# A change to a kernel

A Trainium2 kernel in Tile. Each change is traced through the code before it is run; then its result is given, and at the end why.

## The inputs

From the reference program:

~~~python
D_MODEL = 1024
BATCH = 1
SEQ = 256
DEPTH = 2
CHUNK = 64
Q_BLOCK = 128
ROPE_THETA = 500000.0
HEAD_DIM = 64
MLA_HEADS = 8
DIFF_HEADS = 4
FOX_HEADS = 4
D_MIX = (MLA_HEADS + DIFF_HEADS + FOX_HEADS) * HEAD_DIM
MLA_Q_RANK = 384
MLA_KV_RANK = 256
MLA_NOPE = 64
MLA_ROPE = 32
MLA_V = HEAD_DIM
DIFF_QK = HEAD_DIM // 2
DIFF_V = HEAD_DIM
DIFF_ROT = DIFF_QK // 4
DIFF_W = DIFF_HEADS * HEAD_DIM
FOX_W = FOX_HEADS * HEAD_DIM
IN_SPLITS = (MLA_Q_RANK, MLA_KV_RANK, MLA_ROPE,
             DIFF_W, DIFF_W, DIFF_W,
             FOX_W, FOX_W, FOX_W, FOX_HEADS)
IN_COLS = MLA_Q_RANK + MLA_KV_RANK + MLA_ROPE + 3 * DIFF_W + 3 * FOX_W + FOX_HEADS
N_EXPERTS = 16
N_GROUPS = 4
GROUP_SIZE = N_EXPERTS // N_GROUPS
TOP_K = 2
D_EXPERT = 512
DEEPNORM_ALPHA = (2 * DEPTH) ** 0.25
DEEPNORM_BETA = (8 * DEPTH) ** -0.25
LN_EPS = 1e-5
RMS_EPS = 1e-6
NEG_INF = -1e30
F32 = jnp.float32
DEPTH_2 = 1
QBLK = 128
EPS = 1e-6
REC_HEADS = 4
REC_DK = 128
REC_DV = 128
ATT_HEADS = 8
def setup_inputs(seed=0):
    out = dict(first_inputs(seed))
    for name, value in second_inputs(seed + 1).items():
        if name != "x":
            out[name + "_2"] = value
    return out
def setup_inputs(seed=0):
    import zlib
    import numpy as np
    out = dict(_drawn_inputs(seed))
    spreads = {}
    factors = {'mla_q_norm_g': 8.0,
     'mla_kv_norm_g': 3.451,
     'diff_lam_k1': 3.684,
     'diff_subln_g': 2.792,
     'norm1_g_2': 3.137,
     'norm2_g_2': 5.682,
     'lb_logits_2': 6.311,
     'rec_out_g_2': 8.0,
     'q_norm_g_2': 8.0,
     'k_norm_g_2': 8.0,
     'idx_k_norm_g_2': 3.944,
     'idx_k_norm_b_2': 5.08,
     'attn_out_g_2': 8.0,
     'b_rg_2': 6.687,
     'b_re_2': 8.0}
    for name, (base, spread) in spreads.items():
        noise = np.random.default_rng([zlib.crc32(name.encode()), seed]).standard_normal(out[name].shape)
        drawn = base * np.exp(spread * noise) if base else spread * noise
        out[name] = jnp.asarray(drawn.astype(out[name].dtype))
    for name, factor in factors.items():
        out[name] = (out[name] * factor).astype(out[name].dtype)
    return out
~~~

## The kernel

This version passes the check below. Parts that the changes do not touch are left out, as marked.

~~~python
import math
from contextlib import ExitStack
import numpy as np
import concourse.bass as bass
import concourse.tile as tile
from concourse import mybir
from concourse._compat import with_exitstack
F32 = mybir.dt.float32
F32R = mybir.dt.float32r
BF = mybir.dt.bfloat16
I32 = mybir.dt.int32
U8 = mybir.dt.uint8
AF = mybir.ActivationFunctionType
ALU = mybir.AluOpType
AX = mybir.AxisListType
S = 256
RING = 1024
D = 1024
P = 128
ALPHA = 4 ** 0.25
NEG = -1e30
PI2 = 2 * math.pi
TABLES = "natural_log_exp_and_others"
WPOOL = 3
# ... lines 25 to 39 stand in the diff
LEVELS = (1, 2, 4, 8, 16, 32, 64)
HALVES = (slice(0, P), slice(P, 3 * P))
# ... lines 42 to 48 stand in the diff
        en = ctx.enter_context
        self.cp = en(tc.tile_pool(name="cp", bufs=1))
        self.wp = en(tc.tile_pool(name="wp", bufs=self.NW))
        self.rp = en(tc.tile_pool(name="rp", bufs=self.NR))
        self.bp = en(tc.tile_pool(name="bp", bufs=self.NB))
        self.mp = en(tc.tile_pool(name="mp", bufs=2))
        self.sp = en(tc.tile_pool(name="sp", bufs=2))
        self.pp = en(tc.tile_pool(name="pp", bufs=2, space=bass.MemoryType.PSUM))
        self.dp = en(tc.tile_pool(name="dp", bufs=1, space=bass.MemoryType.DRAM))
        en(tc.manual_schedule())
        self.flip = 0
    def ps(self, name, tag):
        return self.pp.tile([P, 512], F32, name=name, tag=tag)
# ... lines 62 to 68 stand in the diff
        return self.mp.tile(shape, dt, name=name, tag="m1", bufs=6)
    def r4(self, name):
        return self.rp.tile([P, 4, S], F32, name=name, tag="r")
    def scratch(self, name):
        tile, o = self.m1([P, S], name), [0]
        def cut(shape):
            n = math.prod(shape)
            v = tile[:, o[0]:o[0] + n]
            o[0] += n
            if len(shape) == 2:
                v = v.rearrange("p (a b) -> p a b", a=shape[0])
            elif len(shape) == 3:
                v = v.rearrange("p (a b c) -> p a b c", a=shape[0], b=shape[1])
            return v
        return cut
    def dbg(self, name, ap):
        if name in self.dbg_aps:
            self.nc.sync.dma_start(self.dbg_aps[name], ap)
    def wload(self, src, shape, name, pool="w"):
        if pool in "24":
            w = (self.m2 if pool == "2" else self.m4)([P] + list(shape), name)
        else:
            w = {"w": self.wp, "r": self.rp, "b": self.bp}[pool].tile([P] + list(shape), F32, name=name, tag=pool)
        self.nc.sync.dma_start(w, src)
        return w
    def evac(self, out, in_, scale=None, bias=None, eng=None):
        nc = self.nc
        if eng is None:
            eng = "av"[self.flip % 2]
            self.flip += 1
        if eng == "a":
            if bias is not None:
                nc.scalar.activation(out, in_, AF.Identity, bias=bias, scale=1.0 if scale is None else scale)
            else:
                nc.scalar.activation(out, in_, AF.Copy, scale=1.0 if scale is None else scale)
        else:
            if scale is None and bias is None:
                nc.vector.tensor_copy(out, in_)
            elif bias is None:
                nc.vector.tensor_scalar(out, in_, scale, None, op0=ALU.mult)
            else:
                nc.vector.tensor_scalar(out, in_, scale, bias, op0=ALU.mult, op1=ALU.add)
    def loads(self):
        nc, A, cp = self.nc, self.A, self.cp
        xv = A["x"][0].rearrange("(i p) d -> i p d", p=P)
        self.x_in = [self.m4([P, D], f"x_in{i}") for i in range(2)]
        c = self.c = {}
        def pack(name, lay):
            t = cp.tile([P, sum(w for _, w in lay)], F32, name=name)
            nc.scalar.dma_start(t, A[name])
            o = 0
            for k, w in lay:
                c[k] = t[:, o:o + w]
                o += w
        pack("pk0", PACK0)
        for i in range(2):
            nc.sync.dma_start(self.x_in[i], xv[i])
        self.pos_i = self.m1([P, S], "pos_i", I32)
        nc.scalar.dma_start(self.pos_i, A["posb"])
        pack("pk1", PACK1)
        self.masks = self.m2([P, 384], "masks")
        nc.scalar.dma_start(self.masks, A["k_masks"])
        self.lam = self.m1([P, 256], "lam")
# ... lines 132 to 178 left out
    def rope_tables(self):
        nc, c = self.nc, self.c
        rot = self.r4("rot")
        for j, n in enumerate(("m", "d")):
            a, s = self.ang.pop(j)
# ... lines 184 to 192 left out
    def rope_again(self):
# ... lines 194 to 196 left out
        for j, n in enumerate(("Cm", "Sm", "Cd", "Sd")):
# ... lines 198 to 202 left out
        pr = t([2, 2, 32])
# ... lines 204 to 213 left out
    def ln_scale(self, st, eng):
        nc, sp = self.nc, self.sp
        mv = sp.tile([P, 2], F32, name="mv")
        nc.vector.bn_aggr(mv, st)
# ... lines 218 to 233 left out
    def to_T(self, xn, hT, g, b, i, tag="t"):
        nc = self.nc
        for k4 in range(2):
            pt = self.ps("pt", tag)
            for k in range(4):
                nc.tensor.transpose(pt[:, k * P:(k + 1) * P], xn[:, 4 * k4 + k, :], self.c["ident"])
            for k in range(4):
                kk = 4 * k4 + k
                self.evac(hT[:, kk, i * P:(i + 1) * P], pt[:, k * P:(k + 1) * P], g[:, kk:kk + 1], b[:, kk:kk + 1],
                          "av"[k4])
    def ln_in(self):
# ... lines 245 to 248 left out
        for i in range(2):
            x = self.x_in[i].rearrange("p (j f) -> p j f", j=2)
            st = self.stats()
            for j in range(2):
                self.nc.vector.bn_stats(st[:, j, :], x[:, j, :])
            self.ln_apply([x[:, j, :] for j in range(2)], self.ln_scale(st, "p"), xn[:, i])
# ... lines 255 to 263 left out
    def rstd_bc(self, pss, n, name):
        nc = self.nc
        t = self.m1([P, pss.shape[1]], name)
# ... lines 267 to 269 left out
    def proj(self, ps, w, hT, c0, m, nk=8):
        for k in range(nk):
            self.nc.tensor.matmul(ps, w[:, k, c0:c0 + m], hT[:, k, :], start=(k == 0), stop=(k == nk - 1))
    def hl_tile(self, x, parts, i):
        nc = self.nc
        hi, lo = parts
        t = slice(i * P, (i + 1) * P)
        for j in range(2):
            k = slice(4 * j, 4 * j + 4)
# ... lines 279 to 284 left out
    def wahead(self, upto, eng=None):
        nc = self.nc
        while self.wi < min(upto, len(self.wq)):
            n, w, h = self.wq[self.wi]
            src = w[:, 2 * h:2 * h + 2, :]
            wr = self.rp.tile([P, 2, 2, w.shape[2]], F32R, name="wr", tag="r")
# ... lines 291 to 295 left out
    def quarters(self, n, eng=None):
        for h in range(4):
            j = [t[0::2] for t in self.wq].index((n, h))
            self.wahead(j + AHEAD, eng)
            wr = self.wparts.pop((n, h))
# ... lines 301 to 303 left out
    def proj3(self, n, parts, outs, eng=None, tok=False):
        xs = parts
        for q in self.quarters(n, eng):
# ... lines 307 to 310 left out
            for ps, c0, m, first in outs:
                j = 0
                for a, b in ((0, 0), (0, 1), (1, 0)):
                    for k in range(2):
                        w, x = ws[a][:, k, :], xs[b][:, 2 * h + k, :]
                        l, r = (x, w) if tok else (w, x)
                        self.nc.tensor.matmul(ps, l[:, c0:c0 + m], r, start=first and h == 0 and j == 0,
                                              stop=h == 3 and j == 5, skip_group_check=True)
# ... lines 319 to 321 left out
    def spill(self, hT, i, scale, name, eng=None, tag="t"):
        t = self.m4([P, D], "xs")
# ... lines 324 to 327 left out
    def unspill(self, ds, name):
        x = self.big([P, 2, D], name)
        for i, d in enumerate(ds):
# ... lines 331 to 346 left out
    def scores(self, ps, q, k, mask):
        nc = self.nc
        nc.tensor.matmul(ps[:, 0:P], q[:, 0:P], k[:, 0:P], start=True, stop=False, skip_group_check=True)
        nc.tensor.matmul(ps[:, P:3 * P], q[:, P:S], k, start=False, stop=mask is None, skip_group_check=True)
        if mask is not None and mask.shape[1] == P:
            nc.tensor.matmul(ps.rearrange("p (a b) -> p a b", a=2)[:, :, 0:P], self.c["identb"],
                             mask[:, None, :].to_broadcast([P, 2, P]), start=False, stop=True, skip_group_check=True)
        elif mask is not None:
            nc.tensor.matmul(ps[:, 0:384], self.c["identb"], mask, start=False, stop=True, skip_group_check=True)
    def softmax(self, sc, E):
        nc, sp = self.nc, self.sp
        nm = sp.tile([P, 2], F32, name="nm2", bufs=4)
        sm = sp.tile([P, 2], F32, name="sm2", bufs=4)
        for i, s in enumerate(HALVES):
            nc.vector.reduce_max(nm[:, i:i + 1], sc[:, s], axis=AX.X, negate=True)
            nc.scalar.activation(E[:, s], sc[:, s], AF.Exp, bias=nm[:, i:i + 1], accum_out=sm[:, i:i + 1])
        r = sp.tile([P, 2], F32, name="r2", bufs=4)
# ... lines 364 to 376 left out
    def pv(self, po, heads):
        for j in range(2):
            for e, (PT, *v) in enumerate(heads):
                o = po[64 * e:64 * e + 64, :]
                rhs, out = ((PT[:, 0:256], o[:, 0:256]), (PT[:, 256:384], o[:, 128:256]))[j]
                self.nc.tensor.matmul(out, v[j], rhs, start=(j == 0), stop=(j == 1), skip_group_check=True)
    def pipe(self, units, filler, per=1.0, ext=0, lag=2):
        n = len(units)
        due = 0.0
        for t in range(n + lag + 2):
# ... lines 387 to 393 left out
            for st, lg in ((3, lag + 2), (1, lag), (2, lag + 1)):
                u = t - lg
                if 0 <= u < n and units[u][st] is not None:
                    units[u][st]()
    def units(self, nheads, q, k, mask, v, finish, soft=None, norm=None):
        st = {}
        def mk(g):
            def fS():
                ps = self.ps("s", "s")
                self.scores(ps, q(g), k(g), mask)
                E = st["E", g] = self.m2([P, 384], "E")
# ... lines 405 to 408 left out
            def fT():
                st["PT", g] = self.transp(st.pop(("E", g)))
            def fV():
                po = self.ps("po", "o")
                self.pv(po, [(st.pop(("PT", h)), v(h, 0), v(h, 1)) for h in (g - 1, g)])
                st["f"] = finish(g // 2, po)
            def fN():
                norm(g // 2, st["f"])
# ... lines 417 to 431 left out
    def to_tok(self, hT, x, i, scale, eng=None, tag="t"):
        v = x.rearrange("t (q k) -> t k q", k=8)
        for k4 in range(2):
            pt = self.ps("pxt", tag)
            for k in range(4):
                self.nc.tensor.transpose(pt[:, k * P:(k + 1) * P], hT[:, 4 * k4 + k, i * P:(i + 1) * P],
                                         self.c["ident"])
            self.evac(v[:, 4 * k4:4 * k4 + 4, :], pt.rearrange("t (k q) -> t k q", k=4), scale, eng=eng)
    def out_mm(self, acc, oT, w, i, n, c0, c1):
        for cc in range(c0, c1):
            self.nc.tensor.matmul(acc, oT[:, cc, i * P:(i + 1) * P], w[cc][:, n * 512:(n + 1) * 512],
                                  start=(cc == 0), stop=(cc == 7), skip_group_check=True)
    def mixer_loads(self, l):
# ... lines 445 to 447 left out
        order = []
        for n, w in WIN_TILES:
            order.append((n, pw[:, o:o + 8 * w].rearrange("p (k f) -> p k f", k=8), [8, w]))
            o += 8 * w
        uq = self.A["p_uq"][l]
        order[3:3] = [("uqn", uq[:, :1536].rearrange("p (k f) -> p k f", k=3), [3, 512]),
                      ("uqr", uq[:, 1536:].rearrange("p (k f) -> p k f", k=3), [3, 256]),
                      ("ukv", self.A["p_ukv"][l].rearrange("p (k f) -> p k f", k=2), [2, 1024])]
        for n, src, shape in order:
            W[n] = self.wload(src, shape, "w_" + n)
# ... lines 458 to 468 left out
    def mixer(self, l, hT, parts, W, ada, mid, tr, load):
# ... lines 470 to 531 left out
        def fox_cum():
            QKf = fox["QKf"] = self.big([P, 2, 4, S], "QKf")
            pcu = self.ps("pcu", "a")
            for h in range(4):
                nc.tensor.matmul(pcu[32 * h:32 * h + 32, :S], c["ident"][r4, 32 + h:33 + h].to_broadcast([4, 32]), ffs[r4],
                                 start=True, stop=True, tile_position=(32, 32 * h), skip_group_check=True)
# ... lines 538 to 540 left out
            for h in range(4):
                q = slice(h * 32, (h + 1) * 32)
                nc.gpsimd.tensor_scalar(QKf[64:96, 0, h, :], cum[q], au[q, 0:1], au[q, 1:2], op0=ALU.mult, op1=ALU.add)
                nc.gpsimd.tensor_scalar(QKf[64:96, 1, h, :], cum[q], au[q, 2:3], au[q, 3:4], op0=ALU.mult, op1=ALU.add)
        def fox_qk(n, t, sc):
            pd = self.ps("pfq", "a")
            yield from self.proj3(n, parts, [(pd[:, j * S:(j + 1) * S], j * P, P, j == 0) for j in range(2)])
            for j in range(4):
                h = slice(j % 2 * 64, j % 2 * 64 + 64)
# ... lines 550 to 554 left out
        def filler():
# ... lines 556 to 558 left out
            for step in FILL[l]:
# ... lines 560 to 563 left out
                elif step == "c":
                    fox_cum()
                    yield
                elif step == "a":
                    W["ada"] += self.ada_loads(ADA_MX[l][ADA_1[l]:])
                elif step in "123456789":
                    load(int(step))
                elif step == "x":
                    xt.append(self.unspill(xd, "xres"))
                    W["wo"] += self.out_loads(self.A["p_w_out"][l], OUT[0][0], OUT[0][2])
                elif step == "A":
                    next(ada, None)
                    yield
                else:
                    i = "op".index(step)
# ... lines 579 to 585 left out
        r4 = slice(32, 36)
# ... lines 587 to 602 left out
            pr = self.ps("pr", "o")
# ... lines 604 to 608 left out
        for hp in range(4):
# ... lines 610 to 617 left out
            if hp in KMC:
                j = KMC.index(hp)
# ... lines 620 to 622 left out
        vm = self.m4([P, 2, 8, 64], "vm")
# ... lines 624 to 636 left out
        def mkd(u):
            hh, t = divmod(u, 2)
            hp, g = divmod(u, 4)
            def fS():
                ps = self.ps("sd", "s")
                q = slice(32 * g, 32 * g + 32)
# ... lines 643 to 678 left out
        st = self.stats()
        for n in range(2):
            self.add_stats(xt, acc[0][n], 0, n, st)
        self.ln_rest(xt, 0, self.ln_scale(st, "p"), xn)
        st = self.stats()
        for n in range(2):
            a = acc[1][n] if acc[1] else self.ps("pout", "s")
            self.out_mm(a, oT, wo, 1, n, cc[1], 8)
            self.add_stats(xt, a, 1, n, st)
        sc = self.ln_scale(st, "p")
# ... lines 689 to 691 left out
    def stats(self):
        return self.sp.tile([P, 2, 6], F32, name="st", bufs=3)
    def add_stats(self, xt, a, i, n, st):
        h = xt[:, i, n * 512:(n + 1) * 512]
        self.nc.vector.tensor_add(h, h, a)
        self.nc.vector.bn_stats(st[:, n, :], h)
    def ln_rest(self, xt, i, sc, xn, eng="av"):
        self.ln_apply([xt[:, i, n * 512:(n + 1) * 512] for n in range(2)], sc, xn[:, i], eng)
    def split(self, xn, parts, i):
        nc = self.nc
        hi, lo = parts
        nc.scalar.activation(hi[:, i], xn[:, i], AF.Copy)
        nc.gpsimd.tensor_tensor(lo[:, i], xn[:, i], hi[:, i].bitcast(F32), op=ALU.subtract)
    def router_mm(self, hT, w, n, pr, i):
        for k in range(8):
            self.nc.tensor.matmul(pr[:, i * n:(i + 1) * n], hT[:, k, i * P:(i + 1) * P], w[:, k, :],
                                  start=(k == 0), stop=(k == 7))
    def router1(self, pr):
        nc, c, sp = self.nc, self.c, self.sp
        t = self.scratch("r_s")
        sc = t([2, 16])
        nc.scalar.activation(sc, pr[:, :32].rearrange("p (i e) -> p i e", i=2), AF.Exp, scale=-1.0)
        nc.vector.tensor_scalar(sc, sc, 1.0, None, op0=ALU.add)
        nc.vector.reciprocal(sc, sc)
        bi = t([2, 16])
        nc.vector.tensor_tensor(bi, sc, c["rb"][:, None, :].to_broadcast([P, 2, 16]), op=ALU.add)
        b8 = bi.rearrange("p i (g j) -> p (i g) j", g=4)
        hi, sm, gs = t([8, 2]), t([8, 3]), t([8])
        nc.vector.tensor_tensor(hi, b8[:, :, 0:2], b8[:, :, 2:4], op=ALU.max)
        nc.vector.tensor_tensor(sm[:, :, 0:2], b8[:, :, 0:2], b8[:, :, 2:4], op=ALU.add)
        nc.vector.tensor_tensor(sm[:, :, 2], hi[:, :, 0], hi[:, :, 1], op=ALU.add)
        nc.vector.reduce_max(gs, sm, axis=AX.X)
        mask, _ = self.pick(gs.rearrange("p (i g) -> p i g", i=2), bi, t)
        def gates():
            g = bi
            nc.vector.tensor_tensor(g, sc, mask, op=ALU.mult)
            s = t([2])
            nc.vector.reduce_sum(s, g, axis=AX.X)
            nc.vector.reciprocal(s, s)
            nc.vector.tensor_tensor(g, g, s[:, :, None].to_broadcast([P, 2, 16]), op=ALU.mult)
            return g
        return mask, gates
    def ranks(self, x, gt, ge, rk):
        nc = self.nc
        a = x[:, :, None, :].to_broadcast([P, 2, 4, 4])
        b = x[:, :, :, None].to_broadcast([P, 2, 4, 4])
        nc.vector.tensor_tensor(gt, a, b, op=ALU.is_gt)
        nc.vector.tensor_tensor(ge, a, b, op=ALU.is_ge)
        nc.vector.copy_predicated(gt, self.c["tri4"][:, None].to_broadcast([P, 2, 4, 4]), ge)
        nc.vector.reduce_sum(rk, gt, axis=AX.X)
        return rk
    def pick(self, gs, val, t):
        nc, c, sp = self.nc, self.c, self.sp
        gt, ge = t([2, 4, 4]), t([2, 4, 4])
        rg = self.ranks(gs, gt, ge, t([2, 4]))
        ing = t([2, 4])
        nc.gpsimd.tensor_scalar(ing, rg, 0.5, 1.5, op0=ALU.is_lt, op1=ALU.mult)
        tmp, xs = t([2, 4, 4]), t([2, 4])
        nc.vector.scalar_tensor_tensor(tmp.rearrange("p i g j -> p (i g) j"),
                                       rg.rearrange("p i g -> p (i g)")[:, :, None].to_broadcast([P, 8, 4]), 0.5,
                                       val.rearrange("p i (g j) -> p (i g) j", g=4), op0=ALU.is_lt, op1=ALU.mult)
        nc.vector.reduce_sum(xs, tmp.rearrange("p i g j -> p i j g"), axis=AX.X)
        rk = self.ranks(xs, gt, ge, t([2, 4]))
        mask = sp.tile([P, 2, 16], BF, name="p_mask", bufs=1)
        nc.vector.tensor_tensor(mask.rearrange("p i (g j) -> p i g j", g=4),
                                rk[:, :, None, :].to_broadcast([P, 2, 4, 4]),
                                ing[:, :, :, None].to_broadcast([P, 2, 4, 4]), op=ALU.is_lt)
        return mask, xs
    def moe_loads(self, W, SEQ, late):
        order = [x for pr in range(7) for x in ((pr, 0), (pr, 1), (pr - 1, 2)) if x[0] >= 0]
        order += [(6, 2), (7, 0), (7, 1), (7, 2)]
        seq = [(pr, n, e, h) for pr, n in order for h in range(2) for e in range(2)]
        jobs = list(range(len(seq)))
        if late:
            jobs.insert(late[1], jobs.pop(late[0]))
        w, srcs = {}, {}
        def load(upto):
            if isinstance(upto, tuple):
                upto = 4 * order.index(upto) + 4
            for j in jobs[len(w):max(upto, len(w))]:
                pr, n, e, h = seq[j]
                src = W(2 * pr + e)[n]
                if n < 2:
                    src, m, name = src.rearrange("(p k) f -> p k f", k=8)[:, 4 * h:4 * h + 4, :], 4, "we"
                else:
                    src, m, name = src.rearrange("(c p) f -> p c f", p=P)[:, 2 * h:2 * h + 2, :], 2, "wd"
                t, k = [], 0
                for pool in PARTS.get(SEQ[j], SEQ[j]):
                    d = k + m // {"w": 1, "b": 1, "r": 2, "4": 2, "2": 4}[pool]
                    srcs[j] = src[:, k:d, :]
                    t.append(self.wload(srcs[j], [d - k, src.shape[2]], name, pool))
                    k = d
                w[seq[j]] = [x[:, k, :] for x in t for k in range(x.shape[1])]
                srcs[j] = t[-1], srcs[j]
        def lend():
            js = [j for j in range(16) if SEQ[j] == "w"][-2:]
            return [x for j in js for x in w[seq[j]]], [srcs[j] for j in js]
        def use(pr, n):
            return [w[pr, n, e, 0] + w[pr, n, e, 1] for e in range(2)]
        return load, use, lend
    def moe(self, blk, loads, parts, g, b, mask, gates_fn, W, yacc, colscale, last, fill=iter(())):
        nc, c, sp = self.nc, self.c, self.sp
        hi, lo = parts
        pp = self.ps("ppos", "o")
        nc.tensor.matmul(pp[:, 0:16], c["tri"], mask[:, 0, :], start=True, stop=True)
        nc.tensor.matmul(pp[:, 16:32], c["onesb"], mask[:, 0, :], start=True, stop=False)
        nc.tensor.matmul(pp[:, 16:32], c["tri"], mask[:, 1, :], start=False, stop=True)
        po1 = sp.tile([P, 2, 16], F32, name="m_po", bufs=1)
        nc.vector.tensor_tensor(po1, pp[:, :32].rearrange("p (i e) -> p i e", i=2), mask, op=ALU.mult)
        Gq, xT = {}, {}
        def onehot(q):
            G = Gq[q] = self.m2([P, 2, 4, 64], "G", F32R)
            for i in range(2):
                nc.vector.tensor_tensor(
                    G[:, i], c["it1"][:, None, 0:64].to_broadcast([P, 4, 64]),
                    po1[:, i, 4 * q:4 * q + 4][:, :, None].to_broadcast([P, 4, 64]), op=ALU.is_equal)
        def gather(q):
            x = xT[q] = self.big([P, 8, 256], "xT")
            for k in range(8):
                pg = self.ps("pg", "st"[k % 2])
                n = 0
                for i in range(2):
                    for part in (hi, lo):
                        nc.tensor.matmul(pg[:, :256], part[:, i, k, :], Gq[q][:, i].rearrange("p e s -> p (e s)"),
                                         start=(n == 0), stop=(n == 3))
                        n += 1
                self.evac(x[:, k, :], pg[:, :256], g[:, k:k + 1], b[:, k:k + 1], "av"[k % 2])
        onehot(0)
        pc = self.ps("pcnt", "o")
        nc.tensor.matmul(pc[0:1, 0:16], c["onesb"][:, 0:1], mask[:, 0, :], start=True, stop=False)
        nc.tensor.matmul(pc[0:1, 0:16], c["onesb"][:, 0:1], mask[:, 1, :], start=False, stop=True)
        cnt = sp.tile([1, 1], F32, name="m_cnt", bufs=1)
        nc.vector.reduce_max(cnt, pc[0:1, 0:16], axis=AX.X)
        flag = sp.tile([1, 1], I32, name="m_flag", bufs=1)
        nc.vector.tensor_scalar(flag, cnt, 64.5, None, op0=ALU.is_gt)
        gather(0)
# ... lines 828 to 831 left out
        gov = sp.tile([P, 2, 16], F32, name="m_gov", bufs=1)
        nc.gpsimd.tensor_scalar(gov, po1, 64.5, None, op0=ALU.is_gt)
        nc.gpsimd.tensor_tensor(gov, gov, gates, op=ALU.mult)
        gt17 = sp.tile([P, 2, 17], F32, name="m_g17", bufs=1)
        nc.vector.tensor_copy(gt17[:, :, 0:16], gates)
        nc.vector.tensor_copy(gt17[:, :, 16:17], c["tid"][:, :, None])
        load, use, lend = loads
        load(MOE_FIRST[blk])
        self.overflow(parts, g, b, W, flag, gov, yacc, colscale, *lend())
        load((0, 2))
        st = [{} for _ in range(8)]
        def expand(pr, n):
            x, o = xT[pr // 2], (pr % 2) * 128
            pz = self.ps("pz", "a")
            w = use(pr, n)
            for k in range(8):
                for e in range(2):
                    nc.tensor.matmul(pz[64 * e:64 * e + 64, :], x[:, k, o + 64 * e:o + 64 * e + 64], w[e][k],
                                     start=(k == 0), stop=(k == 7), skip_group_check=True)
            if n == 0:
                sil = st[pr]["sil"] = self.m2([P, 512], "sil")
                nc.scalar.activation(sil, pz, AF.Silu)
                if pr == 7 and colscale is None:
                    nc.scalar.preload_act_table_set(TABLES)
            else:
                a = st[pr]["a"] = self.m2([P, 512], "act")
                nc.vector.tensor_mul(a, st[pr].pop("sil"), pz)
        def slots(pr):
            G = Gq[pr // 2]
            p17 = self.ps("p17", "o")
            for i in range(2):
                nc.tensor.matmul(p17[:, 0:17], G[:, i, 2 * (pr % 2):2 * (pr % 2) + 2, :].bitcast(F32), gt17[:, i, :],
                                 start=(i == 0), stop=(i == 1))
            s17 = sp.tile([P, 17], F32, name="m_s17", bufs=2)
            nc.vector.tensor_copy(s17, p17[:, 0:17])
            GT = st[pr]["GT"] = self.m1([P, S], "GT", F32R)
            nc.vector.tensor_scalar(GT, c["it1"], s17[:, 16:17], None, op0=ALU.is_equal)
            ge = st[pr]["ge"] = sp.tile([P, 1], F32, name="m_ge", bufs=3)
            for e in range(2):
                nc.gpsimd.tensor_scalar(ge[64 * e:64 * e + 64], s17[64 * e:64 * e + 64, 2 * pr + e:2 * pr + e + 1],
                                        1.0, None, op0=ALU.mult)
        def turn(pr):
            a = st[pr].pop("a")
            pa = self.ps("pa", "t")
            for f in range(4):
                nc.tensor.transpose(pa[:, f * P:(f + 1) * P], a[:, f * P:(f + 1) * P], c["ident"])
            aT = st[pr]["aT"] = self.m2([P, 4, P], "aT")
            nc.scalar.activation(aT.rearrange("p f t -> p (f t)"), pa, AF.Copy)
        def shrink(pr):
            aT, ge, w = st[pr].pop("aT"), st[pr].pop("ge"), use(pr, 2)
            yh = self.m4([P, D], "yh", F32R)
            yl = self.m4([P, D], "yl", F32R)
            st[pr]["y"] = yh, yl
            py = [self.ps("py", "o") for n in range(2)]
            order = [(n, f) for n in range(2) for f in range(4)]
            if pr == 7:
                order.sort(key=lambda t: t[1] // 2)
            for n, f in order:
                for e in range(2):
                    nc.tensor.matmul(py[n][64 * e:64 * e + 64, :], aT[:, f, 64 * e:64 * e + 64],
                                     w[e][f][:, n * 512:(n + 1) * 512], start=(f == 0), stop=(f == 3),
                                     skip_group_check=True)
            for n in range(2):
                s = slice(n * 512, (n + 1) * 512)
                if colscale is None:
                    nc.scalar.activation(yh[:, s], py[n], AF.Copy, scale=ge)
                    nc.vector.scalar_tensor_tensor(yl[:, s], py[n], ge, yh[:, s].bitcast(F32), op0=ALU.mult,
                                                   op1=ALU.subtract)
                else:
                    yf = self.m2([P, 512], "yf")
# ... lines 902 to 943 stand in the diff
        nc, c = self.nc, self.c
        v = nc.values_load(flag[0:1, 0:1], min_val=0, max_val=1)
        with self.tc.If(v > 0):
            for i in range(2):
                hT = [x.rearrange("p (k t) -> p k t", k=4) for x in places[:2]]
                for k in range(8):
                    pt = self.ps("opt", "t")
                    for n, part in enumerate(parts):
                        nc.tensor.matmul(pt[:, :P], part[:, i, k, :].bitcast(F32), c["ident"],
                                         start=(n == 0), stop=(n == 1))
                    self.evac(hT[k // 4][:, k % 4, :], pt[:, :P], g[:, k:k + 1], b[:, k:k + 1])
                for e in range(16):
                    pz = []
                    for n in range(2):
                        z = self.ps("oz", "a")
                        src = W(e)[n].rearrange("(p k) f -> p k f", k=8)
                        for k in range(8):
                            w = places[2 + k % 2]
                            nc.gpsimd.dma_start(w, src[:, k, :])
                            nc.tensor.matmul(z, hT[k // 4][:, k % 4, :], w, start=(k == 0), stop=(k == 7))
                        pz.append(z)
                    a = places[4]
                    nc.scalar.activation(a, pz[0], AF.Silu)
                    nc.vector.tensor_mul(a, a, pz[1])
                    pa = self.ps("opa", "t")
                    for f in range(4):
                        nc.tensor.transpose(pa[:, f * P:(f + 1) * P], a[:, f * P:(f + 1) * P], c["ident"])
                    aT = places[5].rearrange("p (f t) -> p f t", f=4)
                    nc.scalar.activation(aT.rearrange("p f t -> p (f t)"), pa, AF.Copy)
                    src = W(e)[2].rearrange("(c p) f -> p c f", p=P)
                    for n in range(2):
                        py = self.ps("opy", "o")
                        s = slice(n * 512, (n + 1) * 512)
                        for f in range(4):
                            w = places[2 + f % 2]
                            nc.gpsimd.dma_start(w, src[:, f, s])
                            nc.tensor.matmul(py, aT[:, f, :], w, start=(f == 0), stop=(f == 3))
                        if colscale is None:
                            nc.vector.scalar_tensor_tensor(yacc[:, i, s], py, gov[:, i, e:e + 1], yacc[:, i, s],
                                                           op0=ALU.mult, op1=ALU.add)
                        else:
                            t = places[6]
                            nc.vector.scalar_tensor_tensor(t, py, gov[:, i, e:e + 1], colscale[:, s], op0=ALU.mult,
                                                           op1=ALU.mult)
                            nc.vector.tensor_add(yacc[:, i, s], yacc[:, i, s], t)
            for t, src in again:
                nc.gpsimd.dma_start(t, src)
    def prep2(self):
        nc, c, cp, sp = self.nc, self.c, self.cp, self.sp
        t = self.scratch("prep")
        e = t([8])
        nc.scalar.activation(e, c["ccol"], AF.Exp, scale=-1.0)
        nc.gpsimd.tensor_scalar(e, e, 1.0, None, op0=ALU.add)
        nc.vector.reciprocal(e, e)
        cz = c["cz"] = cp.tile([P, 8], F32, name="cz")
        nc.gpsimd.tensor_tensor(cz, c["ccol"], e, op=ALU.mult)
        m = t([4])
        nc.vector.tensor_tensor(m, c["lbl"][:, 0, :], c["lbl"][:, 1, :], op=ALU.max)
        ex = t([2, 4])
        nc.gpsimd.tensor_tensor(ex, c["lbl"], m[:, None, :].to_broadcast([P, 2, 4]), op=ALU.subtract)
        nc.scalar.activation(ex, ex, AF.Exp)
        nc.gpsimd.tensor_tensor(m, ex[:, 0, :], ex[:, 1, :], op=ALU.add)
        nc.vector.reciprocal(m, m)
# ... lines 1007 to 1025 left out
    def ada(self, blocks, W, tag="t", late=False):
        nc, c = self.nc, self.c
        def rows(j):
            pa = self.ps("pada", tag)
            for k4 in range(2):
                w = W[2 * j + k4]
                for k in range(4):
                    nc.tensor.matmul(pa[32 * k:32 * k + 32, :], c["cz"][:, 4 * k4 + k:4 * k4 + k + 1].to_broadcast([P, 32]), w[:, k, :],
                                     start=(k4 == 0), stop=(k4 == 1), tile_position=(0, 32 * k), skip_group_check=True)
            return pa
        def column(b, part):
# ... lines 1037 to 1039 left out
            h = slice(n * 64, (n + 1) * 64)
            for k in range(8):
                nc.tensor.matmul(pm[h, k:k + 1], pv[:, k, :], c["aug"][:, 0:1], start=True, stop=True,
                                 skip_group_check=True)
# ... lines 1044 to 1048 left out
        for j, b in enumerate(blocks):
# ... lines 1050 to 1061 left out
    def row_in(self, d, name):
        g = self.m4([P, D], name)
# ... lines 1064 to 1076 left out
    def square2(self, hT, sq, i):
        t = slice(i * P, (i + 1) * P)
        for j in range(2):
            self.nc.scalar.activation(sq[:, 4 * j:4 * j + 4, t], hT[:, 4 * j:4 * j + 4, t], AF.Square)
    def rms2(self, hT, sq, parts, fill):
# ... lines 1082 to 1086 left out
        for i in range(2):
            t = slice(i * P, (i + 1) * P)
# ... lines 1089 to 1103 left out
    def mixer2(self, xT, hT, W, load):
# ... lines 1105 to 1107 left out
        def tick():
            while bg and next(bg[0], self) is self:
                bg.pop(0)
# ... lines 1111 to 1120 left out
        def ik_p():
# ... lines 1122 to 1129 left out
            iw = sp.tile([P, 16], F32, name="iw", bufs=1)
# ... lines 1131 to 1151 left out
        lmi = self.m4([P, 7, P], "lm", I32)
# ... lines 1153 to 1161 left out
        def six():
            for h in range(8):
                ps = self.ps("six", "s")
                p = slice(64 * (h % 2), 64 * (h % 2) + 64)
# ... lines 1166 to 1168 left out
                for i, s in enumerate(HALVES):
# ... lines 1170 to 1179 left out
        def topk():
            for rd in range(8):
                for i, s in enumerate(HALVES):
# ... lines 1183 to 1236 left out
        for j, e in enumerate(lfs):
# ... lines 1238 to 1289 left out
        for j in range(2):
            ps = self.ps("pdg", "s")
            for h in range(4):
                t = slice(j * P, (j + 1) * P)
# ... lines 1294 to 1299 left out
        def lev_d(lv):
            cc = LEVELS[lv]
            M = Ms[lv] = self.m4([P, 4, S], "M")
            bv, mv = lev(bb, cc), lev(M, cc)
            n = bv.shape[1]
# ... lines 1305 to 1322 left out
        def lev_p(lv):
            M = Ms.pop(lv)
# ... lines 1325 to 1351 left out
        def cross_d():
            M = Ms["x"] = self.m4([P, 4, S], "M")
# ... lines 1354 to 1359 left out
        def cross_m():
            M = Ms["x"]
            nc.scalar.activation(M[:, :, P:P + 64], bb[:, :, P:P + 64], AF.Exp)
            for o in (slice(0, P), slice(P + 64, S)):
# ... lines 1364 to 1366 left out
        def cross_p():
            M = Ms.pop("x")
# ... lines 1369 to 1373 left out
        def rec_a(h):
            po = self.ps("por", "o")
            v = slice(h * P, (h + 1) * P)
            nc.tensor.matmul(po[:, 0:128], ri[:, 0, v], atd[:, 0, h], start=True, stop=False, skip_group_check=True)
            nc.tensor.matmul(po[:, 128:256], ri[:, 0, v], atx[:, h], start=False, stop=False, skip_group_check=True)
            nc.tensor.matmul(po[:, 128:256], ri[:, 1, v], atd[:, 1, h], start=False, stop=True, skip_group_check=True)
# ... lines 1380 to 1383 left out
        def rec_b(h):
            pq = self.ps("prs", "o")
# ... lines 1386 to 1403 left out
        def omm(a, i, n, c0, c1):
            for cc in range(c0, c1):
                src = sg if cc < 4 else attT
                nc.tensor.matmul(a, src[:, cc % 4, i * P:(i + 1) * P], W["wo"][cc][:, n * 512:(n + 1) * 512],
                                 start=(cc == 0), stop=(cc == 7), skip_group_check=True)
# ... lines 1409 to 1445 left out
        load(8)
# ... lines 1447 to 1455 left out
        def res(i, accs, xn):
            ss = sp.tile([P, 2], F32, name="ss")
            for n in range(2):
                s = slice(n * 512, (n + 1) * 512)
# ... lines 1460 to 1479 left out
        pr = self.ps("prt", "o")
# ... lines 1481 to 1525 left out
    def run(self):
# ... lines 1527 to 1537 left out
        for l in range(2):
# ... lines 1539 to 1548 left out
            loads = self.moe_loads(We, MOE_SEQ[0], LATE[0])
# ... lines 1550 to 1555 left out
            yacc = self.big([P, 2, D], "yacc")
            self.to_tok(h1T, yacc[:, 0, :], 0, ALPHA, "a", "s")
# ... lines 1558 to 1561 left out
            self.to_tok(h1T, yacc[:, 1, :], 1, ALPHA, "a", "s")
            next(fill, None)
            xn2, sts = [], []
            def last(i, n):
                if i == 0 and n == 0:
                    xn2.append(self.big([P, 2, 8, P], "xn2"))
                if n == 0:
                    sts.append(self.stats())
                nc.vector.bn_stats(sts[i][:, n, :], yacc[:, i, n * 512:(n + 1) * 512])
                if n == 1:
                    self.ln_rest(yacc, i, self.ln_scale(sts[i], LNE), xn2[0], "aa" if i == 0 else "av")
            self.moe(0, loads, parts, g, b, mask, gates, We, yacc, None, last, fill)
# ... lines 1574 to 1598 left out
        loads = self.moe_loads(We, MOE_SEQ[1], LATE[1])
        xt, parts, h3T, pr, g2b = self.mixer2(hT, hp, W, loads[0])
# ... lines 1601 to 1603 left out
        def last(i, n):
            s = slice(n * 512, (n + 1) * 512)
            nc.sync.dma_start(self.out[0, i * P:(i + 1) * P, s], xt[:, i, s])
        self.moe(1, loads, parts, self.mcol[:, 4, :], self.mcol[:, 3, :], mask, gates, We, xt, g2b, last)
# ... lines 1608 to 1623 left out
def host_consts():
# ... lines 1625 to 1649 left out
    for i, cc in enumerate(LEVELS):
# ... lines 1651 to 1657 left out
def host_layout(inp):
    c, dram = host_consts()
    c = dict(c)
    def rows(a, n):
        a = a.reshape(1, -1)
        return np.broadcast_to(a, (P, a.shape[1]))
# ... lines 1664 to 1723 left out
def kernel(**inputs):
# ... lines 1725 to 1728 left out
    for name, a in host_layout({n: np.asarray(v) for n, v in inputs.items()}).items():
        arrays[f"in_{name}"] = a
        A[name] = nc.dram_tensor(f"in_{name}", a.shape, mybir.dt.from_np(a.dtype), kind="ExternalInput").ap()
# ... lines 1732 to 1736 left out
~~~

## The check

Each version is built for the chip and then run in the instruction-level simulator with its race detector on. The run must end, and the outputs must be finite and agree with the reference within bounds. A version can fail by a data race, a semaphore race, a deadlock, NaN or inf, wrong values, a read of memory that it has not written, or a refusal by the build. The simulator fills memory that was never written with NaN and refuses most reads of bytes that still belong to an earlier tile. Tile gives a tile its slot at its first write; tiles of one tag take their slots in the order in which the code first writes them, while other ready work may be reordered; a deadlock over slots is found when the kernel is built.

## Change 1, to the kernel above

~~~diff
--- before.py
+++ after.py
@@ -25,15 +25,15 @@
 OUT = ("bbbr", (), (0, 1, 2, 3)), ("wwbr", (0, 1), (2, 3))
 FILL = ("qkvcfgh5xaoAoAoopppp", "qkvcfgh5xaoAoAoAopppp")
 PT1 = "to"
-AHEAD = 6
+AHEAD = 5
 KMC, FLG = (1, 3), 3
 EXT, EXT2 = 0, 0
 LATE = (3, 21), (3, 20)
 PARTS = {"r": "rr", "x": "r4", "y": "44", "z": "422", "q": "2222"}
 GATHER = (1, 3, 5)
 MOE_FIRST = 22, 21
-MOE_SEQ = ("wwwqwwwwwwrryxrbwwwwbbwwwwwwwwwrrrbwwwwbbwwwwwwwwwrrrbwwwwbbwwwwwwwwwrrrbwwwwbbwwwwwwwwwwwwwwwwr",
- "wwwqwwwwwwwrrxwwbwbbrwwwwwwwwwwrrwwbwbbrwwwwwwwwwwrrwwbwbbrwwwwwwwwwwrrwwbwbbrwwwwwwwwwwwwwwwwwr")
+MOE_SEQ = ("wwwqwwwwwwrryyrbwwwwbbwwwwwwwwwrrrbwwwwbbwwwwwwwwwrrrbwwwwbbwwwwwwwwwrrrbwwwwbbwwwwwwwwwwwwwwwwr",
+ "wwwqwwwwwwwrrywwbwbbrwwwwwwwwwwrrwwbwbbrwwwwwwwwwwrrwwbwbbrwwwwwwwwwwrrwwbwbbrwwwwwwwwwwwwwwwwwr")
 LNE, ADA_AT, ADA_1 = "p", "ak0", (2, 3)
 PER, PER2 = 1.1, 1.5
 ADA_MX, ADA_TR = ((0, 1, 2, 3), (4, 6, 7, 8, 9), (11,)), (5, 10)
@@ -42,7 +42,7 @@
 class Net:
     NW = 13
     NB = 7
-    NR = 7
+    NR = 6
     def __init__(self, ctx, tc, A, out, dbg=None, stop=None):
         self.tc, self.nc, self.A, self.out = tc, tc.nc, A, out
         self.dbg_aps, self.stop = dbg or {}, stop
@@ -62,7 +62,7 @@
     def big(self, shape, name, dt=F32):
         return self.bp.tile(shape, dt, name=name, tag="b")
     def m4(self, shape, name, dt=F32):
-        return self.mp.tile(shape, dt, name=name, tag="m4", bufs=3)
+        return self.mp.tile(shape, dt, name=name, tag="m4", bufs=4)
     def m2(self, shape, name, dt=F32):
         return self.mp.tile(shape, dt, name=name, tag="m2", bufs=5)
     def m1(self, shape, name, dt=F32):
@@ -902,42 +902,41 @@
                     nc.vector.scalar_tensor_tensor(yf, py[n], ge, colscale[:, s], op0=ALU.mult, op1=ALU.mult)
                     nc.scalar.activation(yh[:, s], yf, AF.Copy)
                     nc.vector.tensor_tensor(yl[:, s], yf, yh[:, s].bitcast(F32), op=ALU.subtract)
-        def scatter(pr):
-            GT = st[pr].pop("GT")
-            ys = st[pr].pop("y")
-            for i in range(2):
-                for n in range(2):
-                    s = slice(n * 512, (n + 1) * 512)
-                    pt = self.ps("psc", "s")
-                    for j, y in enumerate(ys):
-                        nc.tensor.matmul(pt, GT[:, i * P:(i + 1) * P], y[:, s], start=(j == 0), stop=(j == 1),
-                                         skip_group_check=True)
-                    nc.vector.tensor_tensor(yacc[:, i, s], yacc[:, i, s], pt, op=ALU.add)
-                    if pr == 7:
-                        last(i, n)
+        def scatter(*prs):
+            GTs, ys = [st[pr].pop("GT") for pr in prs], [st[pr].pop("y") for pr in prs]
+            ops = [(G, y) for G, yy in zip(GTs, ys) for y in yy]
+            order = [(i, n) for n in range(2) for i in range(2)]
+            if prs[-1] == 7:
+                order.sort()
+            for i, n in order:
+                s = slice(n * 512, (n + 1) * 512)
+                pt = self.ps("psc", "s")
+                for j, (G, y) in enumerate(ops):
+                    nc.tensor.matmul(pt, G[:, i * P:(i + 1) * P], y[:, s], start=(j == 0), stop=(j == len(ops) - 1),
+                                     skip_group_check=True)
+                nc.vector.tensor_tensor(yacc[:, i, s], yacc[:, i, s], pt, op=ALU.add)
+                if prs[-1] == 7:
+                    last(i, n)
         for pr in range(7):
             expand(pr, 0)
-            if pr > 1:
-                scatter(pr - 2)
+            expand(pr, 1)
             if pr > 0:
-                turn(pr - 1)
-            expand(pr, 1)
+                shrink(pr - 1)
             slots(pr)
+            turn(pr)
+            if pr in GATHER:
+                gather(GATHER.index(pr) + 1)
+            elif pr > 0:
+                scatter(pr - 2, pr - 1)
             if pr % 2 == 0 and pr < 6:
                 onehot(pr // 2 + 1)
-            if pr > 0:
-                shrink(pr - 1)
-            if pr in GATHER:
-                gather(GATHER.index(pr) + 1)
             load((pr + 1, 2))
-        turn(6)
-        scatter(5)
         shrink(6)
         expand(7, 0)
-        scatter(6)
         expand(7, 1)
         slots(7)
         turn(7)
+        scatter(6)
         shrink(7)
         scatter(7)
     def overflow(self, parts, g, b, W, flag, gov, yacc, colscale, places, again):
~~~

### Trace

1. The diff, hunk by hunk.
 - `AHEAD` goes 6 to 5: how many `wr` tiles (tag "r") `quarters` prefetches.
 - `MOE_SEQ`: job 13 of each block goes "x" to "y", that is "r4" to "44": one tile of tag "r" fewer, one of "m4" more.
 - `NR` goes 7 to 6: slots of tag "r".
 - `m4` goes `bufs=3` to `bufs=4`.
 - `scatter` takes several pairs; a PSUM group (tag "s") now has two or four matmuls; its (i, n) order is n-major except when the last pair is 7.
 - The pair loop is reordered: both expands, `shrink(pr-1)`, `slots`, `turn(pr)`, then `gather` or `scatter(pr - 2, pr - 1)`, `onehot`, `load`. The tail is rewritten. Tags touched include "m4" (yh, yl), "m2" (sil, act, aT, G, yf), "m1" (GT), `m_ge`, PSUM "a", "o", "s", "t".

2. Space. A tile of "r" is [P,4,S] F32, 4 KiB per partition; an m4 tile is [P,D] F32, also 4 KiB. One slot goes and one comes, so the SBUF total is unchanged. PSUM keeps `bufs=2` for four tags, eight banks. No refusal for space follows.

3. Does the first weight load of block 0 fit? `load(22)` takes positions 0 to 21. With job 3 moved to position 21, these are jobs 0 to 21. From "wwwqwwwwwwrryyrbwwwwbb":
 - "w" is jobs 0-2, 4-9, 16-19 = 13, which is `NW`.
 - "r" is jobs 10, 11, 14, two tiles each = 6, the new `NR`.
 - "m4" is jobs 12 and 13, two each = 4, the new bufs.
 - "b" is jobs 15, 20, 21 = 3.
 
 Jobs 12 and 13 are the first halves of (1,1), released by `expand(1, 1)`, which precedes `shrink(0)` in trip 1. This closes for block 0.

4. Block 1, "wwwqwwwwwwwrrywwbwbbr": `load(21)` reaches jobs 0 to 20. "r" is jobs 11, 12, 20 = 6 tiles; "m4" is job 13 = 2 tiles of the four. The two left over matter in step 8. `AHEAD` and `NR` fall together, so the prefetch keeps its margin in the printed lines; other "r" users in the mixers stand in lines left out.

5. The schedule by hand.
 - Trip 0: expand(0,0), expand(0,1), slots(0), turn(0), onehot(1).
 - Trip 1: expand(1,·), shrink(0), slots(1), turn(1), gather(1).
 - Trip 2: expand(2,·), shrink(1), slots(2), turn(2), scatter(0,1), onehot(2).
 - Trip 3: shrink(2), gather(2). Trip 4: shrink(3), scatter(2,3).
 - Trip 6: shrink(5), scatter(4,5).
 - Tail: shrink(6), pair 7's expands, slots(7), turn(7), scatter(6), shrink(7), scatter(7).
 
 Every pair is scattered once. At pr = 1 the elif is not reached because 1 is in `GATHER`, so no pair -1 is popped. `xT[1]` is written in trip 1 before trip 2 reads it. `Gq[1]` comes from trip 0, before gather(1).

6. Are the small tags sufficient?
 - GT: pairs 0, 1, 2 are live at trip 2 before scatter(0,1), three of six m1 slots.
 - `m_ge`: two live of three.
 - m2 in trip 1: G0, G1, aT0, sil1, act1 make five. sil1 is free after the multiply, so block 1's `yf` takes that place, and the second `yf` waits for the first to be read. aT0 is free after shrink(0)'s matmuls, before aT1.
 - PSUM "o": two `py` are evacuated before `p17` follows.
 - The group in `scatter` starts only at j = 0 and stops at the last operand. Its four operands are F32R tiles as before. The sum over two pairs is the same sum.
 
 These close.

7. How many m4 tiles must live together? In `shrink`, `yh = self.m4([P, D], "yh", F32R)` and `yl = self.m4([P, D], "yl", F32R)`. Both are read only by that pair's `scatter`.
 - In the old loop `scatter(pr - 2)` preceded `shrink(pr - 1)`, so two m4 tiles were enough.
 - In the new one, trip 2 runs shrink(1) before `scatter(0, 1)`: yh0, yl0, yh1, yl1 must all exist before any of them is released. That is four.
 
 Block 0 has `colscale` None and four slots, so nothing printed there holds a fifth.

8. Does anything hold an m4 slot through block 1's expert loop? The call is `self.moe(1, loads, parts, ..., We, xt, g2b, last)`, so `colscale` is g2b. Every `shrink` reads it, up to shrink(7): `nc.vector.scalar_tensor_tensor(yf, py[n], ge, colscale[:, s], ...)`. It is a [P, 1024] row.
 
 The one printed maker of such a row is `row_in`, with `g = self.m4([P, D], name)`. The line in `mixer2` that makes g2b is left out, so its tag is inferred. The slot counts agree: block 0's opening fills every m4 slot with weights (three before, four now), while block 1's takes two fewer in both versions, as if rows held the rest. The old bufs of 3 is also g2b plus one yh/yl pair.

9. Slots in block 1 with g2b in m4. After expand(1,1) the two tiles of job 13 are released.
 - Trip 1, shrink(0): slot A = g2b, B = yh0, C = yl0, D free.
 - Trip 2, shrink(1): yh1 takes D on its first write. yl1's first write, `nc.vector.tensor_tensor(yl[:, s], yf, yh[:, s].bitcast(F32), op=ALU.subtract)`, needs a fifth slot.
 - A is freed only after shrink(7). B and C are freed by scatter(0,1), as is D.
 - scatter(0,1)'s first PSUM group ends with `y[:, s]` of yl1, so it needs the write that is waiting. Its vector add also comes after that write.
 
 No reordering breaks the cycle: the release of yh0 needs all of scatter(0,1)'s (i, n) groups, and each one reads yl1.

10. The remaining places.
 - `last` is called when `prs[-1] == 7` with the order sorted to (0,0), (0,1), (1,0), (1,1), so `xn2` and `sts` are appended in the order the callback expects.
 - In the tail, scatter(6) frees its two tiles before shrink(7), so only the paired scatters exceed the slots.
 - The weight queue follows `order`, and uses go expand(pr,0), expand(pr,1), shrink(pr-1), the same order.

11. Weighing. Space, PSUM groups, operands and the one-hot and gather order hold. The fault is the demand on m4 in block 1: g2b plus two yh/yl pairs is five tiles for four slots, with the only release behind the blocked write. It holds on every schedule if g2b is an m4 tile, which the printed lines make likely but do not show outright. A slot cycle is found when the kernel is built, before any value is computed. The forecast is a deadlock.

Verdict before the run: it deadlocks (chance of passing: 14 in 100).

### Result

The version deadlocked.

~~~text
DeadlockException: Deadlock detected!
Tile yl_14556 (needed by I-14578, InstTensorTensor from kernel.py::904) is waiting for a slot of tag 'm4' of pool 'mp' (bufs=4); all of that tag's slots are held by g2b_11736, yh_14395, yh_14555, yl_14396.
Tile we_14643 (needed by I-14644, InstDMACopy from kernel.py::92) is waiting for a slot of tag 'r' of pool 'rp' (bufs=6); all of that tag's slots are held by we_14489, we_14491, we_14505, we_14507, we_14639, we_14641.
If the tiles on a line above must be live at the same time, raise bufs= for their tag or give some of them another tag.
  line 1732, in kernel: with tile.TileContext(nc) as tc:
~~~

## Trying a fix

Step 9 found this fault: `g2b_11736` is its slot A, `yh_14395`, `yl_14396` and `yh_14555` are B, C and D of bufs=4, and `yl_14556` is the blocked fifth. The `we_14643` line on tag 'r' is a wait behind it. Block 1 must scatter singly.

~~~diff
--- before.py
+++ after.py
@@ -927,5 +927,7 @@
             if pr in GATHER:
                 gather(GATHER.index(pr) + 1)
-            elif pr > 0:
+            if pr > 0 and colscale is not None:
+                scatter(pr - 1)
+            elif pr > 0 and pr not in GATHER:
                 scatter(pr - 2, pr - 1)
             if pr % 2 == 0 and pr < 6:
~~~

In block 1, `scatter(pr - 1)` now ends each trip's use of `yh` and `yl`, so with `g2b` at most four m4 tiles are wanted and `yl` waits only on earlier work. Pairs 0 to 5 are scattered once, and the tail does 6 and 7. Block 0 keeps its pairing, and no space is added. The 'r' wait should clear once `expand(3, 0)` can run. A later fault hidden by this deadlock remains the main risk. Chance of passing: 88 in 100.

The patched version passed the check.

The run confirms that block 1's m4 wait is gone and that the tag 'r' wait clears with it; the patched version was not run on a chip. "Block 1 must scatter singly" is too strong: the message also offers more `bufs=` or another tag.

The patch cures the fault. It gives up four-matmul groups in block 1, where pairs 0 to 5 again take 24 vector adds instead of 12. No run tested the other hunks alone.

## Why change 1 failed

The rule that decides the case, that a tile waits for a free slot of its tag, comes from the message. In the starting kernel `scatter(pr - 2)` preceded `shrink(pr - 1)`, so block 1 needed 1 + 2 = 3 m4 tiles, which fit `bufs=3`.

On a chip. The build stops while the instructions are being ordered, so no program exists and nothing reaches a chip.

The trace in hindsight. Step 9 decided it, with the exact holders. Two statements were false and harmless. Step 6 says of `m_ge` "two live of three"; `shrink(pr-1)` pops its `ge` before `slots(pr)` writes the next, so one is live in code order. Step 7 says "Both are read only by that pair's `scatter`", but `yh` is also read inside `shrink`, by the subtraction that makes `yl`. Step 8 inferred the tag of `g2b` from `row_in` and the slot counts, since the line that makes it is left out; the message confirms it. That `AHEAD` 5 suits `NR` 6 in the mixers also rested on left-out lines; the patched version keeps both and passes. The full tag r was not foreseen. The trace named no second fault, and the run showed none.

To carry over. When a change delays a consumer, here so that it takes two producers' results at once, count the tiles of their tag that must live together before the first release, adding any long-lived tile of that tag, here `g2b`, and compare the sum with `bufs`, separately for each call of the function.
